# Token-major fill products at each phase start: four weight chunks re-laid as half-contraction by 512 columns, with matching host packing and transpose placement

A Trainium2 kernel in Tile, reviewed for correctness before it was run.

## The reference

~~~python
import jax, jax.numpy as jnp
from jax import lax
import numpy as np
D_MODEL = 1024
BATCH = 1
SEQ = 256
DEPTH = 2
CHUNK = 64
D_FF = 2816
CONV_W = D_MODEL
CONV_K = 3
CONV_GROUPS = 16
POOL_W = D_MODEL
POOL_WINDOWS = (2, 4, 8, 16)
POOL_GROUPS = len(POOL_WINDOWS)
POOL_GC = POOL_W // POOL_GROUPS
N_BRANCH = 2
IN_COLS = 3 * CONV_W + POOL_W + N_BRANCH * D_MODEL
EPS = 1e-6
kernel_name = "hybrid_conv_pool_gated_macaron"
def rms_norm(x, g):
    xf = x.astype(jnp.float32)
    y = xf * lax.rsqrt(jnp.mean(xf * xf, axis=-1, keepdims=True) + EPS)
    return (y * g.astype(jnp.float32)).astype(x.dtype)
def swiglu(h, w_gate_up, w_down):
    gu = h @ w_gate_up
    g, u = jnp.split(gu, 2, axis=-1)
    return (jax.nn.silu(g) * u) @ w_down
def causal_depthwise_conv(u, w):
    s = u.shape[1]
    u_pad = jnp.pad(u, ((0, 0), (CONV_K - 1, 0), (0, 0)))
    y = w[0] * u_pad[:, 0:s]
    for k in range(1, CONV_K):
        y = y + w[k] * u_pad[:, k:k + s]
    return y
def trailing_mean(u, win):
    s = u.shape[1]
    cs = jnp.cumsum(u, axis=1)
    cs_shift = jnp.pad(cs, ((0, 0), (win, 0), (0, 0)))[:, :s]
    count = jnp.minimum(jnp.arange(1, s + 1), win).astype(jnp.float32)
    return (cs - cs_shift) / count[None, :, None]
def pool_mixer(p, w_pg, b_pg, scale):
    b, s, _ = p.shape
    pf = p.astype(jnp.float32).reshape(b, s, POOL_GROUPS, POOL_GC)
    pooled = jnp.stack([trailing_mean(pf[:, :, gi], win) for gi, win in enumerate(POOL_WINDOWS)], axis=2)
    d = (pooled - pf).astype(p.dtype)
    y = jnp.einsum('bsgc,gcd->bsgd', d, w_pg) + b_pg
    return y.reshape(b, s, POOL_W) * scale
def hybrid_mixer(h, w_in, b_gate, conv_w, w_conv_out, w_pg, b_pg, pool_scale, w_pool_out, w_o):
    z = h @ w_in
    b_g, c_g, v, p, gates = jnp.split(
        z, [CONV_W, 2 * CONV_W, 3 * CONV_W, 3 * CONV_W + POOL_W], axis=-1)
    y_a = (b_g * causal_depthwise_conv(c_g * v, conv_w)) @ w_conv_out
    y_p = pool_mixer(p, w_pg, b_pg, pool_scale) @ w_pool_out
    g = jax.nn.sigmoid((gates + b_gate).astype(jnp.float32)).astype(h.dtype)
    g_a, g_p = jnp.split(g, N_BRANCH, axis=-1)
    return (g_a * y_a + g_p * y_p) @ w_o
def setup_inputs(seed: int = 0) -> dict:
    key = jax.random.key(seed)
    ks = jax.random.split(key, 24)
    f32 = jnp.float32
    def nrm(k, shape, fan_in):
        return jax.random.normal(k, shape, f32) * (fan_in ** -0.5)
    def gain(k, shape):
        return 1.0 + 0.05 * jax.random.normal(k, shape, f32)
    L = DEPTH
    return {
        "x": jax.random.normal(ks[0], (BATCH, SEQ, D_MODEL), f32),
        "ffn1_pre": gain(ks[1], (L, D_MODEL)),
        "ffn1_post": gain(ks[2], (L, D_MODEL)),
        "ffn1_w_gate_up": nrm(ks[3], (L, D_MODEL, 2 * D_FF), D_MODEL),
        "ffn1_w_down": nrm(ks[4], (L, D_FF, D_MODEL), D_FF),
        "mix_pre": gain(ks[5], (L, D_MODEL)),
        "mix_post": gain(ks[6], (L, D_MODEL)),
        "w_in": nrm(ks[7], (L, D_MODEL, IN_COLS), D_MODEL),
        "b_gate": 0.01 * jax.random.normal(ks[8], (L, N_BRANCH * D_MODEL), f32),
        "conv_w": nrm(ks[9], (L, CONV_K, CONV_W), CONV_K),
        "w_conv_out": nrm(ks[10], (L, CONV_W, D_MODEL), CONV_W),
        "w_pool_group": nrm(ks[11], (L, POOL_GROUPS, POOL_GC, POOL_GC), POOL_GC),
        "b_pool_group": 0.01 * jax.random.normal(ks[12], (L, POOL_GROUPS, POOL_GC), f32),
        "pool_scale": gain(ks[13], (L, POOL_W)),
        "w_pool_out": nrm(ks[14], (L, POOL_W, D_MODEL), POOL_W),
        "w_o": nrm(ks[15], (L, D_MODEL, D_MODEL), D_MODEL),
        "ffn2_pre": gain(ks[16], (L, D_MODEL)),
        "ffn2_post": gain(ks[17], (L, D_MODEL)),
        "ffn2_w_gate_up": nrm(ks[18], (L, D_MODEL, 2 * D_FF), D_MODEL),
        "ffn2_w_down": nrm(ks[19], (L, D_FF, D_MODEL), D_FF),
    }
def reference(x, ffn1_pre, ffn1_post, ffn1_w_gate_up, ffn1_w_down,
              mix_pre, mix_post, w_in, b_gate, conv_w, w_conv_out,
              w_pool_group, b_pool_group, pool_scale, w_pool_out, w_o,
              ffn2_pre, ffn2_post, ffn2_w_gate_up, ffn2_w_down):
    for l in range(DEPTH):
        h = swiglu(rms_norm(x, ffn1_pre[l]), ffn1_w_gate_up[l], ffn1_w_down[l])
        x = x + 0.5 * rms_norm(h, ffn1_post[l])
        h = hybrid_mixer(rms_norm(x, mix_pre[l]), w_in[l], b_gate[l], conv_w[l],
                         w_conv_out[l], w_pool_group[l], b_pool_group[l],
                         pool_scale[l], w_pool_out[l], w_o[l])
        x = x + rms_norm(h, mix_post[l])
        h = swiglu(rms_norm(x, ffn2_pre[l]), ffn2_w_gate_up[l], ffn2_w_down[l])
        x = x + 0.5 * rms_norm(h, ffn2_post[l])
    return x
_drawn_inputs = setup_inputs
def setup_inputs(seed=0):
    import zlib
    import numpy as np
    out = dict(_drawn_inputs(seed))
    spreads = {}
    factors = {'b_gate': 8.0, 'b_pool_group': 7.442}
    for name, (base, spread) in spreads.items():
        noise = np.random.default_rng([zlib.crc32(name.encode()), seed]).standard_normal(out[name].shape)
        drawn = base * np.exp(spread * noise) if base else spread * noise
        out[name] = __import__('jax').numpy.asarray(drawn.astype(out[name].dtype))
    for name, factor in factors.items():
        out[name] = (out[name] * factor).astype(out[name].dtype)
    return out
~~~

## The kernel before

This version passed the check below.

~~~python
from contextlib import ExitStack
import numpy as np
import concourse.bass as bass
import concourse.tile as tile
from concourse import mybir
from concourse._compat import with_exitstack
from concourse.masks import make_identity
F32 = mybir.dt.float32
F32R = mybir.dt.float32r
BF16 = mybir.dt.bfloat16
AF = mybir.ActivationFunctionType
ALU = mybir.AluOpType
P = 128
T = 256
D = 1024
DFF = 2816
DEPTH = 2
KT = D // P
NB = T // P
CC = 256
CHUNK = KT * CC
NFU = DFF // CC
WINDOWS = (2, 4, 8, 16)
PAD = 16
EPS = 1e-6
LOOK = 4
NFILL = 3
TAIL = 3
TURN1 = (5, 6)
WARM = 16
TURN0 = (8, 10)
F_BG, F_CW, F_PB, F_PS, F_N = 0, 16, 40, 48, 56
class InOrder:
    def __init__(self, tc, engine):
        self.tc, self.engine = tc, engine
    def __getattr__(self, name):
        f = getattr(self.engine, name)
        return lambda *a, **kw: self.tc.keep_in_program_order(f(*a, **kw))
@with_exitstack
def trunk(ctx: ExitStack, tc: tile.TileContext, x, gains, gcol, feat, wgu1, wd1, win, wco, wpg, wpo, wo, wgu2, wd2, out):
    nc = tc.nc
    pe, act, dve = (InOrder(tc, e) for e in (nc.tensor, nc.scalar, nc.vector))
    const = ctx.enter_context(tc.tile_pool(name="const", bufs=1))
    raws = ctx.enter_context(tc.tile_pool(name="raws", bufs=5))
    whi = ctx.enter_context(tc.tile_pool(name="whi", bufs=LOOK + 1))
    wlo = ctx.enter_context(tc.tile_pool(name="wlo", bufs=LOOK + 1))
    acts = ctx.enter_context(tc.tile_pool(name="acts", bufs=12))
    xts = ctx.enter_context(tc.tile_pool(name="xts", bufs=1))
    gns = ctx.enter_context(tc.tile_pool(name="gns", bufs=2))
    wide = ctx.enter_context(tc.tile_pool(name="wide", bufs=1))
    tmp = ctx.enter_context(tc.tile_pool(name="tmp", bufs=2))
    small = ctx.enter_context(tc.tile_pool(name="small", bufs=4))
    psum = ctx.enter_context(tc.tile_pool(name="psum", bufs=8, space=bass.MemoryType.PSUM))
    def bank():
        return psum.tile([P, 512], F32, name="ps")
    HALF = (slice(0, 512), slice(512, 1024))
    xs = [const.tile([P, D], F32, name=f"x{b}") for b in range(NB)]
    def load_x(b):
        for h in HALF:
            nc.sync.dma_start(xs[b][:, h], x[b * P : (b + 1) * P, h])
    ident = const.tile([P, P], F32, name="ident")
    make_identity(nc, ident)
    mhalf = const.tile([P, 1], F32, name="mhalf")
    nc.gpsimd.memset(mhalf, -0.5)
    invc = const.tile([P, PAD], F32, name="invc")
    for i in range(PAD):
        nc.gpsimd.memset(invc[:, i : i + 1], 1.0 / (i + 1))
    stream = []
    for l in range(DEPTH):
        for wgu, wd in ((wgu1, wd1), (wgu2, wd2)):
            if wgu is wgu2:
                stream += [("in", l, c) for c in (16, 17, 18, 19)]
                for j in range(4):
                    stream += [("in", l, 4 + j), ("in", l, 8 + j), ("in", l, j)]
                stream += [("in", l, c) for c in (12, 13, 14, 15, 20, 21, 22, 23)]
                stream += [("pg", l, 0)]
                stream += [("co", l, j) for j in range(4)]
                stream += [("po", l, j) for j in range(4)]
                stream += [("o", l, j) for j in range(4)]
            n = 1 if wgu is wgu1 else 2
            stream += [(f"gu{n}", l, c) for c in range(2 * NFU)]
            stream += [(f"d{n}", l, c) for c in range(NFU)]
    src = {"gu1": wgu1, "d1": wd1, "gu2": wgu2, "d2": wd2, "in": win, "co": wco, "pg": wpg, "po": wpo, "o": wo}
    ready = {}
    state = {"issued": 0, "used": 0}
    def issue(now=True):
        i = state["issued"]
        state["issued"] = i + 1
        name, l, c = stream[i]
        hi = whi.tile([P, CHUNK], F32R, name="hi")
        lo = wlo.tile([P, CHUNK], F32R, name="lo")
        h = CHUNK // 2
        for s in range(2):
            sl = slice(s * h, (s + 1) * h)
            raw = raws.tile([P, h], F32, name="raw")
            nc.sync.dma_start(raw, src[name][l, c, :, sl])
            parts.append(lambda sl=sl, raw=raw: act.copy(hi[:, sl], raw))
            parts.append(
                lambda sl=sl, raw=raw: dve.tensor_tensor(lo[:, sl], raw, hi[:, sl].bitcast(F32), op=ALU.subtract)
            )
        ready[i] = (hi, lo)
        if now:
            part(4)
    parts = []
    def part(n=1):
        for _ in range(n):
            if parts:
                parts.pop(0)()
    def chunk(name, held=0):
        i = state["used"]
        assert stream[i][0] == name, (stream[i], name)
        state["used"] = i + 1
        top_up(held + 1)
        if state["issued"] == i + 1:
            part(len(parts))
        return ready.pop(i)
    def top_up(held):
        part(len(parts))
        while state["issued"] < min(state["used"] + LOOK + 1 - held, len(stream)):
            part(len(parts))
            issue(False)
    def split(dst, src_ap, between=0):
        hi, lo = dst
        act.copy(hi, src_ap)
        part(between)
        dve.tensor_tensor(lo, src_ap, hi.bitcast(F32), op=ALU.subtract)
    def feat_product(name, acts_hl):
        ps = [bank(), bank()]
        whi_, wlo_ = (t.rearrange("p (k c) -> p k c", c=CC) for t in chunk(name))
        for i in range(2):
            cs = slice(i * P, (i + 1) * P)
            for k in range(KT):
                both, ah, _ = acts_hl[k]
                pe.matmul(ps[i], whi_[:, k, cs], both, start=(k == 0), stop=False)
                pe.matmul(ps[i][:, :T], wlo_[:, k, cs], ah, start=False, stop=(k == KT - 1))
        return ps
    def add_up(ps, tag, out=None):
        t = tmp.tile([P, 2, T], F32, name=tag)
        out = t if out is None else out
        for i in range(2):
            act.copy(t[:, i, :], ps[i][:, T:])
        part()
        for i in range(2):
            dve.tensor_tensor(out[:, i, :], ps[i][:, :T], t[:, i, :], op=ALU.add)
        return out
    def token_product(o, w, acts_hl, b, ks):
        whi_, wlo_ = (t.rearrange("p (k c) -> p k c", c=CC) for t in w)
        for n, (i, w) in enumerate(((0, whi_), (0, wlo_), (1, whi_))):
            for k in ks:
                a = acts_hl[k][1 + i][:, b, :]
                pe.matmul(o, a, w[:, k, :], start=(n == 0 and k == 0), stop=(n == 2 and k == KT - 1))
    def load_gain(l, which):
        g = gns.tile([P, D], F32, name="gain")
        nc.sync.dma_start(g, gains[which, l : l + 1, :].partition_broadcast(P))
        return g
    def rstd(parts, scale):
        v0 = small.tile([P, 1], F32, name="v0")
        dve.tensor_scalar(v0, parts[0], scale / D, scale * EPS, op0=ALU.mult, op1=ALU.add)
        v1 = small.tile([P, 1], F32, name="v1")
        dve.tensor_scalar(v1, parts[1], scale / D, v0, op0=ALU.mult, op1=ALU.add)
        r = small.tile([P, 1], F32, name="r")
        nc.gpsimd.tensor_tensor(r, v1, mhalf, op=ALU.pow)
        return r
    def sumsq(src_half):
        junk = tmp.tile([P, 512], BF16, name="junk", bufs=1)
        s = small.tile([P, 1], F32, name="ss", bufs=8)
        act.activation(junk, src_half, AF.Square, accum_out=s)
        return s
    def post(b, banks, gain, scale):
        u = wide.tile([P, D], F32, name="u")
        mul = lambda s: dve.tensor_tensor(u[:, HALF[s]], banks[s], gain[:, HALF[s]], op=ALU.mult)
        ss = sumsq(banks[0])
        mul(0)
        s1 = sumsq(banks[1])
        if b:
            part()
        r = rstd([ss, s1], scale)
        mul(1)
        for s in range(2):
            dve.scalar_tensor_tensor(
                xs[b][:, HALF[s]], u[:, HALF[s]], r, xs[b][:, HALF[s]], op0=ALU.mult, op1=ALU.add
            )
        if b:
            part()
    def pre(b, gain, r=None):
        if r is None:
            r = rstd([sumsq(xs[b][:, HALF[s]]) for s in range(2)], 1.0)
        xn = wide.tile([P, D], F32, name="xn")
        for s in range(2):
            dve.scalar_tensor_tensor(
                xn[:, HALF[s]], xs[b][:, HALF[s]], r, gain[s], op0=ALU.mult, op1=ALU.mult
            )
        return xn
    def turn(b, s, g=None):
        xn, xt = state["xn"][b], state["next"][0]
        pt = bank()
        for q in range(4):
            k = 4 * s + q
            pe.transpose(pt[:, q * P : (q + 1) * P], xn[:, k * P : (k + 1) * P], ident)
        ks = slice(4 * s, 4 * s + 4)
        if g is not None:
            for q in range(4):
                k = 4 * s + q
                act.mul(xt[:, 0, b, k, :], pt[:, q * P : (q + 1) * P], g[:, k : k + 1])
            for q in range(4):
                k = 4 * s + q
                dve.scalar_tensor_tensor(
                    xt[:, 1, b, k, :], pt[:, q * P : (q + 1) * P], g[:, k : k + 1],
                    xt[:, 0, b, k, :].bitcast(F32), op0=ALU.mult, op1=ALU.subtract,
                )
            return
        split((xt[:, 0, b, ks, :], xt[:, 1, b, ks, :]), pt.rearrange("p (q t) -> p q t", q=4))
    def new_xt():
        xt = xts.tile([P, 2, NB, KT, P], F32R, name="xt")
        return xt, [(xt[:, :, :, k, :], xt[:, 0, :, k, :], xt[:, 1, :, k, :]) for k in range(KT)]
    def act_slot(dtype=F32):
        return acts.tile([P, 2, 512], dtype, name="act", tag="act")
    def split_pair(src_ap):
        t = act_slot(F32R).rearrange("p i (h t) -> p i h t", h=2)
        split((t[:, :, 0, :], t[:, :, 1, :]), src_ap, 1)
        return [(t[:, i], t[:, i, 0, :], t[:, i, 1, :]) for i in range(2)]
    def out_product(name, nchunk, acts_hl, on_block):
        banks = [[bank(), bank()] for _ in range(NB)]
        last = 2 * nchunk - 1
        def step(b, h, kt, w, kk):
            ts_ = slice(b * P, (b + 1) * P)
            wh, wl = (t.rearrange("p (k c) -> p k c", c=D)[:, kk, HALF[h]] for t in w)
            _, ah, al = acts_hl[kt]
            o = banks[b][h]
            pe.matmul(o, ah[:, ts_], wh, start=(kt == 0), stop=False)
            pe.matmul(o, ah[:, ts_], wl, start=False, stop=False)
            pe.matmul(o, al[:, ts_], wh, start=False, stop=(kt == last))
        for c in range(nchunk - TAIL):
            w = chunk(name)
            for kk in range(2):
                for b in range(NB):
                    for h in range(2):
                        step(b, h, 2 * c + kk, w, kk)
        ws = []
        for h in range(2):
            for c in range(TAIL):
                if len(ws) <= c:
                    ws.append(chunk(name, c))
                for kk in range(2):
                    step(0, h, 2 * (nchunk - TAIL + c) + kk, ws[c], kk)
        on_block(0, banks[0])
        n = 0
        for cs in (range(1), range(1, TAIL)):
            for h in range(2):
                for c in cs:
                    for kk in range(2):
                        step(1, h, 2 * (nchunk - TAIL + c) + kk, ws[c], kk)
                        n += 1
                        if n in state["turn0"]:
                            turn(0, state["turn0"].index(n))
                            if n == state["turn0"][0]:
                                issue(False)
                                part(2)
        on_block(1, banks[1])
    def fill(name, n, turns, acts_hl, take):
        ws = [chunk(name, LOOK) for _ in range(n)]
        done = 0
        for b in range(NB):
            for f in range(n):
                if f % 2 == 0:
                    ps = bank()
                for ks in (range(KT // 2), range(KT // 2, KT)):
                    token_product(ps[:, f % 2 * CC : (f % 2 + 1) * CC], ws[f], acts_hl, b, ks)
                    done += 1
                    if done in turns:
                        turn(1, turns.index(done), first[0] if first else None)
                        if turns[-1] == done:
                            first.clear()
                            issue()
                if f % 2 or f + 1 == n:
                    take(b, f, ps)
                if b == NB - 1:
                    top_up(n - 1 - f)
    def turn_back(tok):
        pt = bank()
        for i in range(2):
            for b in range(NB):
                pe.transpose(pt[:, i * T + b * P : i * T + (b + 1) * P], tok[:, b * CC + i * P : b * CC + (i + 1) * P], ident)
        return pt.rearrange("p (i t) -> p i t", i=2)
    def ffn(l, gu, dn, acts_hl, on_block, nfill, turns, gains_):
        slot = act_slot()
        tok = [slot[:, f, :] for f in range(2)]
        def take(b, f, p):
            t = tok[f // 2][:, b * CC : (b + 1) * CC]
            if f % 2:
                sil = tmp.tile([P, CC], F32, name="sil")
                act.activation(sil, p[:, :CC], AF.Silu)
                dve.tensor_tensor(t, p[:, CC:], sil, op=ALU.mult)
            else:
                act.activation(t, p[:, :CC], AF.Silu)
        fill(gu, nfill, turns, acts_hl, take)
        up = feat_product(gu, acts_hl)
        hs = []
        for f in range(NFU):
            if 2 * f + 1 < nfill:
                hs += split_pair(turn_back(tok[f]))
                continue
            if 2 * f < nfill:
                sil = tmp.tile([P, 2, T], F32, name="sil")
                act.copy(sil, turn_back(tok[f]))
            else:
                sil = add_up(feat_product(gu, acts_hl), "sil")
                act.activation(sil, sil, AF.Silu)
                up = feat_product(gu, acts_hl)
            h = add_up(up, "h")
            dve.tensor_tensor(h, h, sil, op=ALU.mult)
            hs += split_pair(h)
        gains_()
        out_product(dn, NFU, hs, on_block)
    def mixer(l, acts_hl, on_block, nfill, turns, gains_):
        ft = small.tile([P, F_N], F32, name="ft", bufs=1)
        nc.sync.dma_start(ft, feat[l])
        col = lambda c: ft[:, c : c + 1]
        slots = [act_slot() for _ in range(2)]
        gtok = [slots[f // 2][:, f % 2, :] for f in range(nfill)]
        def take(b, f, p):
            n = f % 2 + 1
            src_ = p[:, : n * CC].rearrange("p (i c) -> p i c", c=CC)
            act.copy(slots[f // 2][:, :n, b * CC : (b + 1) * CC], src_)
        fill("in", nfill, turns, acts_hl, take)
        def gate(z, g, first):
            for i in range(2):
                act.activation(g[:, i, :], z[:, i, :], AF.Sigmoid, bias=col(F_BG + first + i))
            return g
        def gates():
            slots = [act_slot().rearrange("p f (i t) -> p f i t", i=2) for _ in range(2)]
            return [slots[f // 2][:, f % 2] for f in range(4)]
        ga = gates()
        ps = feat_product("in", acts_hl)
        for f in range(4):
            gate(turn_back(gtok[f]) if f < nfill else add_up(ps, "h"), ga[f], 2 * f)
        ys = []
        for j in range(4):
            c_sb = add_up(feat_product("in", acts_hl), "sil")
            v = add_up(feat_product("in", acts_hl), "h")
            u = tmp.tile([P, 2, T + 2], F32, name="cu", bufs=1)
            nc.gpsimd.memset(u[:, :, 0:2], 0.0)
            dve.tensor_tensor(u[:, :, 2:], v, c_sb, op=ALU.mult)
            y = tmp.tile([P, 2, T], F32, name="h")
            for i in range(2):
                tap = lambda n: col(F_CW + n * KT + 2 * j + i)
                act.mul(y[:, i, :], u[:, i, 0:T], tap(0))
                for n in (1, 2):
                    dve.scalar_tensor_tensor(
                        y[:, i, :], u[:, i, n : n + T], tap(n), y[:, i, :], op0=ALU.mult, op1=ALU.add
                    )
            yb = add_up(feat_product("in", acts_hl), "sil")
            dve.tensor_tensor(yb, yb, y, op=ALU.mult)
            ys += split_pair(yb)
        ds_ = []
        for j, win in enumerate(WINDOWS):
            ps = feat_product("in", acts_hl)
            p = tmp.tile([P, 2, PAD + T], F32, name="pool", bufs=3)
            nc.gpsimd.memset(p[:, :, 0:PAD], 0.0)
            add_up(ps, "sil", p[:, :, PAD:])
            s, n = p, 1
            while n < win:
                s2 = tmp.tile([P, 2, PAD + T], F32, name="pool", bufs=3)
                if 2 * n < win:
                    nc.gpsimd.memset(s2[:, :, 0:PAD], 0.0)
                dve.tensor_tensor(s2[:, :, PAD:], s[:, :, PAD:], s[:, :, PAD - n : PAD + T - n], op=ALU.add)
                s, n = s2, 2 * n
            d = tmp.tile([P, 2, T], F32, name="h")
            w1 = win - 1
            for i in range(2):
                dve.tensor_tensor(d[:, i, :w1], s[:, i, PAD : PAD + w1], invc[:, :w1], op=ALU.mult)
            dve.tensor_tensor(d[:, :, :w1], d[:, :, :w1], p[:, :, PAD : PAD + w1], op=ALU.subtract)
            dve.scalar_tensor_tensor(
                d[:, :, w1:], s[:, :, PAD + w1 :], 1.0 / win, p[:, :, PAD + w1 :], op0=ALU.mult, op1=ALU.subtract
            )
            ds_ += split_pair(d)
        gp = gates()
        for f in range(4):
            gate(add_up(feat_product("in", acts_hl), "h"), gp[f], 8 + 2 * f)
        pms = []
        w = [t.rearrange("p (k c) -> p k c", c=CC) for t in chunk("pg")]
        ps = [bank().rearrange("p (i t) -> p i t", i=2) for _ in range(4)]
        for g in range(4):
            for i in range(2):
                for k in range(2):
                    for n, (a, c) in enumerate(((0, 1), (0, 2), (1, 1))):
                        wk = w[a][:, 2 * g + k, i * P : (i + 1) * P]
                        pe.matmul(ps[g][:, i, :], wk, ds_[2 * g + k][c], start=(k + n == 0), stop=(k + n == 3))
        for g in range(4):
            pm = tmp.tile([P, 2, T], F32, name="h")
            for i in range(2):
                t = 2 * g + i
                dve.tensor_scalar(pm[:, i, :], ps[g][:, i, :], col(F_PB + t), col(F_PS + t), op0=ALU.add, op1=ALU.mult)
            pms += split_pair(pm)
        for j in range(4):
            z = add_up(feat_product("co", ys), "h")
            dve.tensor_tensor(ga[j], z, ga[j], op=ALU.mult)
        merged = []
        for j in range(4):
            z = add_up(feat_product("po", pms), "h")
            dve.tensor_tensor(z, z, gp[j], op=ALU.mult)
            dve.tensor_tensor(z, z, ga[j], op=ALU.add)
            merged += split_pair(z)
        gains_()
        out_product("o", 4, merged, on_block)
    plan = []
    for l in range(DEPTH):
        plan += [("ffn", l, "gu1", "d1", 0, 1, 4.0), ("mix", l, None, None, 2, 3, 1.0), ("ffn", l, "gu2", "d2", 4, 5, 4.0)]
    idle = act_slot(BF16)[:, 0, :]
    dve.memset(idle, 0.0)
    silu = tmp.tile([P, 512], BF16, name="junk", bufs=1)
    act.activation(silu, idle, AF.Silu)
    warm = bank()
    for _ in range(WARM):
        pe.matmul(warm, idle[:, :P], idle, start=True, stop=True)
    load_x(0)
    gc = small.tile([P, KT], F32, name="gc", bufs=1)
    act.dma_start(gc, gcol)
    issue(False)
    load_x(1)
    state["next"] = new_xt()
    def scaled(b, r):
        xn = wide.tile([P, D], F32, name="xn")
        for h in HALF:
            dve.tensor_scalar(xn[:, h], xs[b][:, h], r, None, op0=ALU.mult)
        return xn
    r = rstd([sumsq(xs[0][:, h]) for h in HALF], 1.0)
    state["xn"] = [scaled(0, r), None]
    part(2)
    turn(0, 0, gc)
    turn(0, 1, gc)
    part(2)
    ss = [sumsq(xs[1][:, h]) for h in HALF]
    issue(False)
    part(2)
    state["xn"][1] = scaled(1, rstd(ss, 1.0))
    part(2)
    first = [gc]
    for n, (kind, l, gu, dn, ipre, ipost, scale) in enumerate(plan):
        acts_hl = state["next"][1]
        final = n == len(plan) - 1
        state["turn0"] = () if final else TURN0
        nxt = {}
        def gains_(l=l, ipost=ipost, final=final, n=n, nxt=nxt):
            nxt["post"] = load_gain(l, ipost)
            if not final:
                g = load_gain(plan[n + 1][1], plan[n + 1][4])
                nxt["pre"] = [g[:, h] for h in HALF]
        def on_block(b, banks, scale=scale, final=final, nxt=nxt):
            if not final and b == 0:
                state["next"] = new_xt()
            post(b, banks, nxt["post"], scale)
            if final:
                for s in range(2):
                    nc.sync.dma_start(out[b * P : (b + 1) * P, HALF[s]], xs[b][:, HALF[s]])
            else:
                state["xn"][b] = pre(b, nxt["pre"])
        nfill, turns = NFILL, TURN1
        if kind == "ffn":
            ffn(l, gu, dn, acts_hl, on_block, nfill, turns, gains_)
        else:
            mixer(l, acts_hl, on_block, nfill, turns, gains_)
_OUT = (1, T, D)
def _cols(w):
    l, k, n = w.shape
    w = w.reshape(l, KT, P, n // CC, CC).transpose(0, 3, 2, 1, 4)
    return np.ascontiguousarray(w).reshape(l, n // CC, P, CHUNK)
def _rows(w):
    l, k, n = w.shape
    w = w.reshape(l, k // (2 * P), 2, P, n).transpose(0, 1, 3, 2, 4)
    return np.ascontiguousarray(w).reshape(l, k // (2 * P), P, CHUNK)
def _gate_up(w):
    c = _cols(w)
    l = c.shape[0]
    c = c.reshape(l, 2, NFU, P, CHUNK).transpose(0, 2, 1, 3, 4)
    return np.ascontiguousarray(c).reshape(l, 2 * NFU, P, CHUNK)
def kernel(**inputs):
    import concourse.bacc as bacc
    from concourse.bass_utils import run_bass_kernel_spmd
    a = {k: np.asarray(v) for k, v in inputs.items()}
    feat = lambda v: v.reshape(DEPTH, -1, P).transpose(0, 2, 1)
    pg = a["w_pool_group"].reshape(DEPTH, 4, 2, P, CC).transpose(0, 3, 1, 2, 4)
    arrays = {
        "x": np.ascontiguousarray(a["x"].reshape(T, D)),
        "gains": np.stack([a[k] for k in ("ffn1_pre", "ffn1_post", "mix_pre", "mix_post", "ffn2_pre", "ffn2_post")]),
        "gcol": np.ascontiguousarray(a["ffn1_pre"][0].reshape(KT, P).T),
        "feat": np.ascontiguousarray(
            np.concatenate([feat(a[k]) for k in ("b_gate", "conv_w", "b_pool_group", "pool_scale")], axis=2)
        ),
        "wgu1": _gate_up(a["ffn1_w_gate_up"]),
        "wd1": _rows(a["ffn1_w_down"]),
        "win": _cols(a["w_in"]),
        "wco": _cols(a["w_conv_out"]),
        "wpg": np.ascontiguousarray(pg).reshape(DEPTH, 1, P, CHUNK),
        "wpo": _cols(a["w_pool_out"]),
        "wo": _rows(a["w_o"]),
        "wgu2": _gate_up(a["ffn2_w_gate_up"]),
        "wd2": _rows(a["ffn2_w_down"]),
    }
    nc = bacc.Bacc("TRN2", target_bir_lowering=False, num_devices=1)
    args = [nc.dram_tensor(f"in_{k}", v.shape, mybir.dt.from_np(v.dtype), kind="ExternalInput").ap() for k, v in arrays.items()]
    out = nc.dram_tensor("out_y", (T, D), F32, kind="ExternalOutput").ap()
    with tile.TileContext(nc) as tc:
        trunk(tc, *args, out)
    r = run_bass_kernel_spmd(nc, [{f"in_{k}": v for k, v in arrays.items()}], core_ids=[0])
    return r.results[0]["out_y"].reshape(_OUT)
~~~

## The change

Each phase opens with products that need only token block 0, so the tensor engine has work while block 1 is still being normalised and transposed. The change enlarges this fill from three chunks to four and repacks those chunks on the host so that each holds half of the contraction for 512 output columns. Every fill matmul then streams a full 512 columns into one bank, half as many instructions per chunk as before. The transposes of both blocks move to new positions, and the rest of the FFN and mixer is simplified because the fill now covers whole gate/up pairs and all four chunks of the first gate.

~~~diff
--- before.py
+++ after.py
@@ -23,13 +23,13 @@
 WINDOWS = (2, 4, 8, 16)
 PAD = 16
 EPS = 1e-6
 LOOK = 4
-NFILL = 3
+NFILL = 4
 TAIL = 3
-TURN1 = (5, 6)
+TURN1 = (3, 4)
 WARM = 16
-TURN0 = (8, 10)
+TURN0 = (9, 11)
 F_BG, F_CW, F_PB, F_PS, F_N = 0, 16, 40, 48, 56
 class InOrder:
     def __init__(self, tc, engine):
         self.tc, self.engine = tc, engine
@@ -142,14 +142,8 @@
         part()
         for i in range(2):
             dve.tensor_tensor(out[:, i, :], ps[i][:, :T], t[:, i, :], op=ALU.add)
         return out
-    def token_product(o, w, acts_hl, b, ks):
-        whi_, wlo_ = (t.rearrange("p (k c) -> p k c", c=CC) for t in w)
-        for n, (i, w) in enumerate(((0, whi_), (0, wlo_), (1, whi_))):
-            for k in ks:
-                a = acts_hl[k][1 + i][:, b, :]
-                pe.matmul(o, a, w[:, k, :], start=(n == 0 and k == 0), stop=(n == 2 and k == KT - 1))
     def load_gain(l, which):
         g = gns.tile([P, D], F32, name="gain")
         nc.sync.dma_start(g, gains[which, l : l + 1, :].partition_broadcast(P))
         return g
@@ -256,88 +250,81 @@
                             if n == state["turn0"][0]:
                                 issue(False)
                                 part(2)
         on_block(1, banks[1])
-    def fill(name, n, turns, acts_hl, take):
-        ws = [chunk(name, LOOK) for _ in range(n)]
-        done = 0
+    def fill(name, acts_hl, take):
+        ws = [chunk(name, LOOK) for _ in range(NFILL)]
         for b in range(NB):
-            for f in range(n):
-                if f % 2 == 0:
+            for c in range(NFILL):
+                if c % 2 == 0:
                     ps = bank()
-                for ks in (range(KT // 2), range(KT // 2, KT)):
-                    token_product(ps[:, f % 2 * CC : (f % 2 + 1) * CC], ws[f], acts_hl, b, ks)
-                    done += 1
-                    if done in turns:
-                        turn(1, turns.index(done), first[0] if first else None)
-                        if turns[-1] == done:
-                            first.clear()
-                            issue()
-                if f % 2 or f + 1 == n:
-                    take(b, f, ps)
-                if b == NB - 1:
-                    top_up(n - 1 - f)
+                wh, wl = (t.rearrange("p (k c) -> p k c", c=2 * CC) for t in ws[c])
+                for n, (i, w) in enumerate(((0, wh), (0, wl), (1, wh))):
+                    for k in range(KT // 2):
+                        a = acts_hl[c % 2 * (KT // 2) + k][1 + i][:, b, :]
+                        at = (c % 2, n, k)
+                        pe.matmul(ps, a, w[:, k, :], start=(at == (0, 0, 0)), stop=(at == (1, 2, KT // 2 - 1)))
+                if b == 0:
+                    if c + 1 in TURN1:
+                        turn(1, TURN1.index(c + 1), first[0] if first else None)
+                    if c + 1 == TURN1[-1]:
+                        first.clear()
+                        issue()
+                else:
+                    top_up(NFILL - 1 - c)
+                if c % 2:
+                    take(b, c // 2, ps)
     def turn_back(tok):
         pt = bank()
         for i in range(2):
             for b in range(NB):
                 pe.transpose(pt[:, i * T + b * P : i * T + (b + 1) * P], tok[:, b * CC + i * P : b * CC + (i + 1) * P], ident)
         return pt.rearrange("p (i t) -> p i t", i=2)
-    def ffn(l, gu, dn, acts_hl, on_block, nfill, turns, gains_):
+    def ffn(l, gu, dn, acts_hl, on_block, gains_):
         slot = act_slot()
         tok = [slot[:, f, :] for f in range(2)]
         def take(b, f, p):
-            t = tok[f // 2][:, b * CC : (b + 1) * CC]
-            if f % 2:
-                sil = tmp.tile([P, CC], F32, name="sil")
-                act.activation(sil, p[:, :CC], AF.Silu)
-                dve.tensor_tensor(t, p[:, CC:], sil, op=ALU.mult)
-            else:
-                act.activation(t, p[:, :CC], AF.Silu)
-        fill(gu, nfill, turns, acts_hl, take)
-        up = feat_product(gu, acts_hl)
+            sil = tmp.tile([P, CC], F32, name="sil")
+            act.activation(sil, p[:, :CC], AF.Silu)
+            dve.tensor_tensor(tok[f][:, b * CC : (b + 1) * CC], p[:, CC:], sil, op=ALU.mult)
+        fill(gu, acts_hl, take)
         hs = []
-        for f in range(NFU):
-            if 2 * f + 1 < nfill:
-                hs += split_pair(turn_back(tok[f]))
-                continue
-            if 2 * f < nfill:
-                sil = tmp.tile([P, 2, T], F32, name="sil")
-                act.copy(sil, turn_back(tok[f]))
-            else:
-                sil = add_up(feat_product(gu, acts_hl), "sil")
-                act.activation(sil, sil, AF.Silu)
-                up = feat_product(gu, acts_hl)
-            h = add_up(up, "h")
+        for f in range(2, NFU):
+            ps = feat_product(gu, acts_hl)
+            if f == 2:
+                hs += split_pair(turn_back(tok[0]))
+            sil = add_up(ps, "sil")
+            act.activation(sil, sil, AF.Silu)
+            ps = feat_product(gu, acts_hl)
+            if f == 2:
+                hs += split_pair(turn_back(tok[1]))
+            h = add_up(ps, "h")
             dve.tensor_tensor(h, h, sil, op=ALU.mult)
             hs += split_pair(h)
         gains_()
         out_product(dn, NFU, hs, on_block)
-    def mixer(l, acts_hl, on_block, nfill, turns, gains_):
+    def mixer(l, acts_hl, on_block, gains_):
         ft = small.tile([P, F_N], F32, name="ft", bufs=1)
         nc.sync.dma_start(ft, feat[l])
         col = lambda c: ft[:, c : c + 1]
         slots = [act_slot() for _ in range(2)]
-        gtok = [slots[f // 2][:, f % 2, :] for f in range(nfill)]
+        gtok = [slots[f // 2][:, f % 2, :] for f in range(NFILL)]
         def take(b, f, p):
-            n = f % 2 + 1
-            src_ = p[:, : n * CC].rearrange("p (i c) -> p i c", c=CC)
-            act.copy(slots[f // 2][:, :n, b * CC : (b + 1) * CC], src_)
-        fill("in", nfill, turns, acts_hl, take)
-        def gate(z, g, first):
+            act.copy(slots[f][:, :, b * CC : (b + 1) * CC], p.rearrange("p (i c) -> p i c", c=CC))
+        fill("in", acts_hl, take)
+        def gate(z, g, col0):
             for i in range(2):
-                act.activation(g[:, i, :], z[:, i, :], AF.Sigmoid, bias=col(F_BG + first + i))
-            return g
+                act.activation(g[:, i, :], z[:, i, :], AF.Sigmoid, bias=col(F_BG + col0 + i))
         def gates():
             slots = [act_slot().rearrange("p f (i t) -> p f i t", i=2) for _ in range(2)]
             return [slots[f // 2][:, f % 2] for f in range(4)]
         ga = gates()
-        ps = feat_product("in", acts_hl)
+        c_ps = feat_product("in", acts_hl)
         for f in range(4):
-            gate(turn_back(gtok[f]) if f < nfill else add_up(ps, "h"), ga[f], 2 * f)
+            gate(turn_back(gtok[f]), ga[f], 2 * f)
         ys = []
         for j in range(4):
-            c_sb = add_up(feat_product("in", acts_hl), "sil")
+            c_sb = add_up(feat_product("in", acts_hl) if j else c_ps, "sil")
             v = add_up(feat_product("in", acts_hl), "h")
             u = tmp.tile([P, 2, T + 2], F32, name="cu", bufs=1)
             nc.gpsimd.memset(u[:, :, 0:2], 0.0)
             dve.tensor_tensor(u[:, :, 2:], v, c_sb, op=ALU.mult)
@@ -454,13 +441,12 @@
                 for s in range(2):
                     nc.sync.dma_start(out[b * P : (b + 1) * P, HALF[s]], xs[b][:, HALF[s]])
             else:
                 state["xn"][b] = pre(b, nxt["pre"])
-        nfill, turns = NFILL, TURN1
         if kind == "ffn":
-            ffn(l, gu, dn, acts_hl, on_block, nfill, turns, gains_)
+            ffn(l, gu, dn, acts_hl, on_block, gains_)
         else:
-            mixer(l, acts_hl, on_block, nfill, turns, gains_)
+            mixer(l, acts_hl, on_block, gains_)
 _OUT = (1, T, D)
 def _cols(w):
     l, k, n = w.shape
     w = w.reshape(l, KT, P, n // CC, CC).transpose(0, 3, 2, 1, 4)
@@ -468,13 +454,19 @@
 def _rows(w):
     l, k, n = w.shape
     w = w.reshape(l, k // (2 * P), 2, P, n).transpose(0, 1, 3, 2, 4)
     return np.ascontiguousarray(w).reshape(l, k // (2 * P), P, CHUNK)
+def _fill(chunks, at):
+    l = chunks.shape[0]
+    c = chunks[:, at : at + NFILL].reshape(l, NFILL // 2, 2, P, 2, KT // 2, CC).transpose(0, 1, 4, 3, 5, 2, 6)
+    chunks = chunks.copy()
+    chunks[:, at : at + NFILL] = c.reshape(l, NFILL, P, CHUNK)
+    return chunks
 def _gate_up(w):
     c = _cols(w)
     l = c.shape[0]
     c = c.reshape(l, 2, NFU, P, CHUNK).transpose(0, 2, 1, 3, 4)
-    return np.ascontiguousarray(c).reshape(l, 2 * NFU, P, CHUNK)
+    return _fill(np.ascontiguousarray(c).reshape(l, 2 * NFU, P, CHUNK), 0)
 def kernel(**inputs):
     import concourse.bacc as bacc
     from concourse.bass_utils import run_bass_kernel_spmd
     a = {k: np.asarray(v) for k, v in inputs.items()}
@@ -488,9 +480,9 @@
             np.concatenate([feat(a[k]) for k in ("b_gate", "conv_w", "b_pool_group", "pool_scale")], axis=2)
         ),
         "wgu1": _gate_up(a["ffn1_w_gate_up"]),
         "wd1": _rows(a["ffn1_w_down"]),
-        "win": _cols(a["w_in"]),
+        "win": _fill(_cols(a["w_in"]), 16),
         "wco": _cols(a["w_conv_out"]),
         "wpg": np.ascontiguousarray(pg).reshape(DEPTH, 1, P, CHUNK),
         "wpo": _cols(a["w_pool_out"]),
         "wo": _rows(a["w_o"]),
~~~

## The check

The check is the build for the chip, then a run in the instruction-level simulator with its race detector on. The run must end, and the outputs must be finite and agree with the reference within bounds. The ways it can end:

A. it passes
B. a data race: two accesses to the same memory (SBUF, PSUM or DRAM) that nothing orders, a PSUM bank conflict among them
C. a semaphore race: a wait that different increments can meet, or an increment or clear that is not ordered with a wait and can change what the wait sees
D. deadlock or hang: instructions wait on each other for ever, whether the build finds the cycle, the simulator stops, or the run times out
E. NaN or inf turns up in an output or on the way
F. wrong values: finite, but they differ from the reference by more than the check allows
G. a read of memory that was never written or still holds another tile's data, or an access out of bounds
H. the build refuses the kernel: no space, an operand or instruction that the hardware rules do not allow, or a check of the builder such as low-precision accumulation
I. the chip stops the program with an error

## The review, before the run

**Host layout against kernel view.** `_fill` reshapes four chunks to (l, pair 2, i 2, P, khalf 2, k 4, CC). It transposes by `(0, 1, 4, 3, 5, 2, 6)` to (l, pair, khalf, P, k, i, CC).
- Chunk `2*pair + khalf` therefore holds rows of 512 columns, which matches `rearrange("p (k c) -> p k c", c=2 * CC)`.
- The activation index `c % 2 * (KT // 2) + k` selects the same half of K.
- For gate/up the pair is (g_f, u_f), so `p[:, :CC]` is gate and `p[:, CC:]` is up.
- For `win`, `at=16` with stream order 16..19 puts chunk 16+2f+i in `slots[f][:, i]`, and `gtok` reads it back from there. No other code reads those chunks.

**Stream counts.** FFN: 4 + 2·9 = 22 = `2 * NFU`. Mixer: after the fill, `c_ps` takes ("in", 4) and j=0 reuses it, giving 12 chunks for the conv loop. The assert in `chunk` holds throughout. `hs` order stays f0, f1, f2, and so on, because both `turn_back` pairs are appended before h of f=2.

**Weight slots (5).** Let U be `used` when `out_product` ends.
- The tail holds 3 and `issued` = U+2. The `issue(False)` at n=9 makes U+3, and its slot comes from tail chunk 0, last read at n=4.
- In `fill`, chunks 1–3 are already issued. The fourth call runs `top_up(5)` with limit U+4, so it issues one chunk, and the next line flushes its parts. Its slot belongs to tail chunk 1, already read.
- `issue()` after c=3 of block 0 makes five.
- In block 1, `top_up(3,2,1,0)` follows the matmuls of chunk c, so held plus ahead stays at 5.
- First phase: two are issued beforehand, chunks 3 and 4 are issued on demand, and the fifth slot is empty.

**Raw slots (5).** At most two chunks (four raws) have pending parts, and `top_up` flushes before it issues. For its slot, each raw DMA waits only on parts emitted earlier.

**PSUM.** The skill page "PSUM — Partial Sum Buffer" limits one matmul output to a bank of 512 fp32, and `ps` is exactly that.
- One start at (0,0,0) and one stop at (1,2,3) cover 24 matmuls across two chunks. Nothing else writes the bank.
- The transposes after c=2 fall inside the second group but use their own bank.
- First-write order is four output banks, two turns, F0, F1, then turn(1,0), turn(1,1), F2, F3. The last four reuse the banks of block 0's output and of the two block 0 turns, whose readers come earlier in the code.
- In the mixer `c_ps` keeps two banks open across four `turn_back` banks: six of eight.

**Activation slots (12).** FFN: one token slot plus 11 pairs = 12, unchanged. Mixer: peak is ga 2 + ys 4 + ds 4 + gp 2 = 12. The gtok slots are free by then, since all four are transposed before the conv loop.

**Transposes.** Block 1 has 12 tail steps, so 9 and 11 are both reached. `xn` has one slot. `turn(0,1)` at n=11 precedes `pre(1)`, and both `turn(1,·)` calls precede the first block 1 fill matmul. `first` is read at c+1=3 and 4 and cleared afterwards, so both halves of block 1 get `gc`.

**Ordering.** PE, ACT and DVE stay in program order, and every slot wait found points to earlier code, so no cycle forms. Tile supplies the semaphores. In `take`, DVE reads `p[:, CC:]` after ACT made `sil` from the same bank, as before.

**Uninitialised reads.** Each `tok` and `gtok` half receives both block columns before `turn_back`. The fourth `gtok` quarter, unused before, is now written by the two-column `act.copy`.

**Numerics.** The three hi/lo terms and fp32 accumulation are kept; only the summation order changes. float32r with 512 moving columns is already used by `out_product`. Gate bias columns `2*f + i` match chunks 16..19.

**Names.** Both call sites match the new signatures; `token_product` and the return value of `gate` have no users left.

**Least trusted:** the fourth `chunk(name, LOOK)`, the only new on-demand issue inside a running phase. The counts above close it.

Chances: A 93%, B 1%, C 0.5%, D 2%, E 0.5%, F 1.5%, G 0.5%, H 0.9%, I 0.1%.

Forecast: A.

## The result

The version passed the check. It also gave the right result on a Trainium2 chip.

## Which parts matter

Each of these was run through the same check:

- the change without its part at lines 27 to 151 (from `NFILL = 3`) of the kernel before: was refused by the build ("ValueError: cannot reshape array of size 1572864 into shape (2,1,2,128,2,4,256) /   line 488, in kernel: "wgu1": _gate_up(a["ffn1_w_gate_up"]), /   line 474, in _gate_up: return _fill(np.ascontiguousarray(c).reshape(l, 2 * NFU, P, CHUNK), 0)")

## Why

The riskiest place is the agreement between host packing and kernel view. `_fill` reshapes four chunks to (layer, pair, i, P, half, k, CC) and transposes by `(0, 1, 4, 3, 5, 2, 6)` to (layer, pair, half, P, k, i, CC). Chunk `2*pair + half` thus holds four contraction tiles of 512 columns. The kernel views it as `"p (k c) -> p k c", c=2 * CC` and picks the activation tile with `c % 2 * (KT // 2) + k`, so weights and activations meet on the same rows. Had the kernel picked the activation tile with `k` alone, or had the host swapped half and i, shapes would still fit and sums would be wrong (not run).

The one partial run bears on this area. Without the first part, `NFILL` stays 3 while `_fill` is present. The slice then holds 2·3·128·2048 = 1572864 elements, and the target (2,1,2,128,2,4,256) holds 1048576, so numpy refuses the reshape in `_fill`, called from `_gate_up`. This shows that the packing needs an even `NFILL`. It stops before any instruction is traced, so it says nothing of `TURN1`, `TURN0`, slots or banks.

`TURN1` would have mattered next. The new test `c + 1 in TURN1` runs only for block 0, where c + 1 goes from 1 to 4. The old value (5, 6) would never match: block 1 would never be transposed, and its fill would read `xt` bytes without data for this phase (not run). With (3, 4) both transposes precede the first block 1 matmul in code.

Weight slots number five. Let U be `used` when the tail of `out_product` ends.
- The tail holds three chunks and `issued` is U+2.
- The `issue(False)` after n = 9 reuses tail chunk 0, whose last read is n = 4.
- The fourth `chunk(name, LOOK)` has limit U+4 and reuses tail chunk 1, whose last read is n = 10.
- `issue()` after c = 3 reuses tail chunk 2, last read at n = 12.

Each reader stands earlier in code than the new writer, so the wait for a slot points backwards. In block 1, `top_up(NFILL - 1 - c)` comes after the matmuls of chunk c and issues one chunk per trip, for the slot that those matmuls free. Placed before those matmuls, it would write the two DMAs of the new chunk earlier, but the copies that first write the slot would still come after those matmuls, because they wait in `parts` until a later flush (not run).

In PSUM, one group spans two chunks: it starts at `(0, 0, 0)`, stops at `(1, 2, KT // 2 - 1)`, and has 2·3·4 = 24 matmuls. The output is 512 fp32, one whole bank. Starting again at c = 1 would overwrite the first half of the contraction (not run). The transposes that fall between c = 2 and c = 3 write a bank of their own.

The stream also adds up. The FFN takes 4 + 2·9 = 22 gate/up chunks. In the mixer `c_ps` takes chunk 4 and `if j else c_ps` uses it for j = 0, so the conv loop still takes twelve. Appending both `turn_back` pairs before h of f = 2 keeps `hs` in the row order of the down weights.

The evidence does not settle whether the new transpose positions are faster, nor how near any slip is to failing, because no run isolates one.

## On a chip

A chip run of this version is reported to have given the right result, so correctness was confirmed there once; the speed of the longer fill is not shown. A simulator pass by itself leaves real engine timing open: the skill page "PSUM — Partial Sum Buffer" says that the chip does not arbitrate two engines on one bank and quadrant but raises an error and can return wrong data.

## The review in hindsight

The forecast was right. The deciding steps were the transposition of `_fill` followed axis by axis to "The activation index `c % 2 * (KT // 2) + k` selects the same half of K", and the weight-slot count from U+2 to five live chunks. The review named the fourth `chunk(name, LOOK)` as least trusted and closed it by noting that the tail chunk whose slot it takes was already read.

One real gap is small. The review checked that `TURN1` is reached with its new value but did not say that `NFILL`, `TURN1` and `_fill` depend on each other. The partial run shows that dependence for `NFILL` and `_fill`, and it could be read beforehand from `NFILL // 2` in the reshape beside a slice of `NFILL` chunks. That gap had no effect on the outcome.

## What to carry to other kernels

When a weight layout is changed, follow each axis from the host reshape and transpose to the kernel's rearrange and to the index of the other operand; the run with `NFILL` left at 3 shows that a shared constant must move with the packing. Compare sizes with real numbers, but do not stop there, since a permutation of equal sizes raises no shape error. For an accumulation group that spans several chunks, check for a single start, at its first matmul, because the skill page "PSUM — Partial Sum Buffer" says that a matmul flagged as first clears the bits of its whole bank in the quadrants it writes and raises no error.
